# A change to a kernel

A Trainium2 kernel in raw Bass for eight cores. Each change is traced through the code before it is run; then its result is given, and at the end why.

## The inputs

From the reference program:

~~~python
D_MODEL = 1024
BATCH = 8
SEQ = 2048
DEPTH = 4
DEC_BATCH = 128
DEC_SEQ = 4
PAST_LEN = 16384
PAGE_SIZE = 128
N_AB = (DEPTH + 1) // 2
N_C = DEPTH // 2
D_POOL = D_MODEL // 2
POOL_WINDOWS = (2, 4, 8, 16)
N_POOL_GROUPS = len(POOL_WINDOWS)
POOL_GROUP = D_POOL // N_POOL_GROUPS
POOL_HIST = max(POOL_WINDOWS) - 1
D_GMLP = D_MODEL // 2
GMLP_CHUNK = 128
H_GMLP = 4
GMLP_HEAD = D_GMLP // H_GMLP
D_IN_AB = D_POOL + 2 * D_GMLP
D_MIX_AB = D_POOL + D_GMLP
D_CONV = D_MODEL
CONV_WIDTH = 31
CONV_HIST = CONV_WIDTH - 1
D_FF = 4 * D_MODEL
EPS = 1e-6
kernel_name = 'pool_gmlp_conformer_hybrid_step'
def setup_inputs(seed: int = 0) -> dict:
    key = jax.random.key(seed)
    ks = jax.random.split(key, 24)
    f32 = jnp.float32
    def nrm(k, shape, s):
        return s * jax.random.normal(k, shape, f32)
    return {
        'x_prompt': nrm(ks[0], (BATCH, SEQ, D_MODEL), 1.0),
        'x_sample': nrm(ks[1], (DEC_BATCH, DEC_SEQ, D_MODEL), 1.0),
        'state_pool': nrm(ks[2], (N_AB, DEC_BATCH, POOL_HIST, D_POOL), 1.0),
        'state_conv': nrm(ks[3], (N_C, DEC_BATCH, CONV_HIST, D_CONV), 0.5),
        'norm_mix': 1.0 + nrm(ks[4], (DEPTH, D_MODEL), 0.02),
        'norm_ffn': 1.0 + nrm(ks[5], (DEPTH, D_MODEL), 0.02),
        'norm_final': 1.0 + nrm(ks[6], (D_MODEL,), 0.02),
        'ab_w_in': nrm(ks[7], (N_AB, D_MODEL, D_IN_AB), D_MODEL ** -0.5),
        'ab_pool_w': nrm(ks[8], (N_AB, N_POOL_GROUPS, POOL_GROUP, POOL_GROUP), POOL_GROUP ** -0.5),
        'ab_pool_scale': 1.0 + nrm(ks[9], (N_AB, D_POOL), 0.02),
        'ab_ln_g': 1.0 + nrm(ks[10], (N_AB, D_GMLP), 0.02),
        'ab_ln_b': nrm(ks[11], (N_AB, D_GMLP), 0.02),
        'ab_ws': nrm(ks[12], (N_AB, H_GMLP, GMLP_CHUNK, GMLP_CHUNK), GMLP_CHUNK ** -0.5),
        'ab_bs': 1.0 + nrm(ks[13], (N_AB, H_GMLP, GMLP_CHUNK), 0.02),
        'ab_w_out': nrm(ks[14], (N_AB, D_MIX_AB, D_MODEL), D_MIX_AB ** -0.5),
        'c_w_pw1': nrm(ks[15], (N_C, D_MODEL, 2 * D_CONV), D_MODEL ** -0.5),
        'c_w_dw': nrm(ks[16], (N_C, CONV_WIDTH, D_CONV), CONV_WIDTH ** -0.5),
        'c_b_dw': nrm(ks[17], (N_C, D_CONV), 0.02),
        'c_ln_g': 1.0 + nrm(ks[18], (N_C, D_CONV), 0.02),
        'c_ln_b': nrm(ks[19], (N_C, D_CONV), 0.02),
        'c_w_pw2': nrm(ks[20], (N_C, D_CONV, D_MODEL), D_CONV ** -0.5),
        'ffn_w1': nrm(ks[21], (DEPTH, D_MODEL, D_FF), D_MODEL ** -0.5),
        'ffn_w2': nrm(ks[22], (DEPTH, D_FF, D_MODEL), D_FF ** -0.5),
    }
~~~

## The kernel

This version passes the check below. Parts that the changes do not touch are left out, as marked.

~~~python
import itertools
import numpy as np
import concourse.bass as bass
import concourse.mybir as mybir
from concourse.bass_utils import run_bass_kernel_spmd
F32 = mybir.dt.float32
BF16 = mybir.dt.bfloat16
AF = mybir.ActivationFunctionType
ALU = mybir.AluOpType
NCORES = 8
D = 1024
SEQ = 2048
NS = 64
NSEQ = 16
NTOK = SEQ + NS
# ... lines 16 to 18 left out
SLOT = 16384
NB = 32
# ... lines 21 to 26 left out
PC_PSCALE = 72
PC_BDW = 80
PC_LNG = 144
PC_LNB = 208
PC_ABG = 272
PC_N = 280
class Sched:
    def __init__(self, nc):
        self.nc = nc
        self.eng = dict(pe=nc.tensor, act=nc.scalar, dve=nc.vector, pool=nc.gpsimd, sp=nc.sync)
# ... lines 37 to 45 left out
    def _sem(self, src):
        if src not in self.sems:
            self.sems[src] = self.nc.alloc_semaphore("s_" + src)
            self.cnt[src] = 0
        return self.sems[src]
    def place(self, key, space, lo, n, group=None):
# ... lines 52 to 56 left out
        for k, (sp, a, b, g) in self.range.items():
# ... lines 58 to 74 left out
    def _wait(self, e, need):
        for s, c in need.items():
# ... lines 77 to 80 left out
            self.eng[e].wait_ge(self.sems[s], c)
# ... lines 82 to 90 left out
    def op(self, e, reads, writes, fn, after=()):
        self._wait(e, self._deps(reads, list(writes) + list(after)))
        ins = fn(self.eng[e])
        self.cnt[e] += 1
        ins.then_inc(self.sems[e], 1)
        self._commit([(e, self.cnt[e])], reads, writes)
    def dma(self, q, stream, reads, writes, fn, after=()):
# ... lines 98 to 104 left out
        for st, ins in zip(itertools.cycle(names), fn(turns)):
# ... lines 106 to 108 left out
    def final_wait(self, e="sp"):
# ... lines 110 to 113 left out
    def dma_start(self, **kw):
        return next(self.next).dma_start(**kw)
class Tl:
    def __init__(self, x0, n, sample=False):
        self.x0, self.n, self.sample = x0, n, sample
        self.blocks = ["s"] if sample else list(range(x0 // 256, (x0 + n) // 256))
    def xk(self, c=None):
        cs = range(8) if c is None else [c]
        return [("X", b, cc) for b in self.blocks for cc in cs]
    def ak(self, c=None):
        cs = range(8) if c is None else [c]
        return [("A", b, cc) for b in self.blocks for cc in cs]
def build_program(depth_run=DEPTH):
# ... lines 127 to 163 left out
    S = Sched(nc)
    def sb(name, shape, dt=F32):
        return nc.alloc_sbuf_tensor(name, list(shape), dt)
    X = sb("X", [128, 8, NTOK])
    A = sb("A", [128, 8 * NTOK], BF16)
    def At(tl, c):
        n = NS if tl.sample else 512
        lo = tl.x0 // 512 * 4096 + c * n + tl.x0 % 512
        return A[:, lo:lo + tl.n]
    ring = sb("ring", [128, 2, SLOT], BF16)
    pcols = sb("pcols_sb", [128, PC_N])
    ones_b = sb("ones_b", [128, 128], BF16)
    mask4 = sb("mask4_sb", [128, 32, 4], BF16)
    blk4 = sb("blk4_sb", [128, 128], BF16)
    eps_t = sb("eps_t", [128, 1])
    WORKB = 43520
    work = sb("work", [128, WORKB], mybir.dt.uint8)
    psum = nc.alloc_psum_tensor("psum", [128, 8, 512], F32)
# ... lines 182 to 193 left out
    def wbuf(key, off, shape, dt, subs=None, group=None):
# ... lines 195 to 206 left out
    bank_ctr = [0]
    def bank():
        b = bank_ctr[0] % 8
        bank_ctr[0] += 1
        return b
# ... lines 212 to 214 left out
    XT512 = [Tl(512 * t, 512) for t in range(4)] + [Tl(SEQ, NS, sample=True)]
# ... lines 216 to 222 left out
        out.append(e.dma_start(out=pcols[:], in_=pcols_d))
# ... lines 224 to 248 left out
    def load_unit(parts):
# ... lines 250 to 252 left out
        for j in range(NPART):
            st = "d_w%d_%d" % (s, j)
            S._sem(st)
            if j < len(parts):
# ... lines 257 to 262 left out
                nc.gpsimd.dma_start(out=dst, in_=src).then_inc(S.sems[st], 16)
# ... lines 264 to 270 left out
    def norm_apply(tl, rstd, gidx, dst_fn, dst_keys_fn, rkey, chunks=range(8)):
# ... lines 272 to 282 left out
            def mm(e, o=o, b=b):
                for k in range(8):
                    ins = e.matmul(psum[:, b, :n], lhsT=w[:, k, o * 128:(o + 1) * 128], rhs=At(tl, k),
                                   start=(k == 0), stop=(k == 7))
                return ins
# ... lines 288 to 302 left out
    def ffn_layer(layer, next_unit_loader, last, pre_slots, tail=None, late=None, ready=1):
        hid0 = wbuf(("hid", 0), 16384, [8, 512], BF16, 8)
        hid1 = wbuf(("hid", 1), 24576, [8, 512], BF16, 8)
        sq = wbuf(("f_sq",), 32768, [8, 256], BF16)
        rt = wbuf(("f_rt",), 36864, [256], F32)
# ... lines 308 to 314 left out
        def H(q, tl, slot, hooks=None):
# ... lines 316 to 323 left out
                def mm(e, j=j, b=b):
                    for k in range(8):
                        ins = e.matmul(psum[:, b, :n], lhsT=w1[:, k, j * 128:(j + 1) * 128],
                                       rhs=At(tl, k), start=(k == 0), stop=(k == 7))
                    return ins
# ... lines 329 to 336 left out
        def O(tl, slot, hb, hooks=None, lo=0, n=None):
# ... lines 338 to 345 left out
                def mm(e, o=o, b=b):
                    for j in range(8):
                        ins = e.matmul(psum[:, b, :n], lhsT=w2[:, j, o * 128:(o + 1) * 128], rhs=hids[hb][:, j, lo:lo + n],
                                       start=(j == 0), stop=(j == 7))
                    return ins
# ... lines 351 to 357 left out
        for q in range(4):
# ... lines 359 to 361 left out
            for ti, tl in enumerate(tiles):
                hooks = None
                if q == 0:
                    def n_sq(st):
                        S.op("act", st.xk(), [("f_sq",)],
                             lambda e: e.activation(out=sq[:, :, :st.n], in_=X[:, :, st.x0:st.x0 + st.n], func=AF.Square))
                    def n_mid(st):
                        n_ = st.n
                        b = bank()
                        def mm(e):
                            for c in range(8):
                                ins = e.matmul(psum[:, b, :n_], lhsT=ones_b[:], rhs=sq[:, c, :n_], start=(c == 0),
                                               stop=(c == 7))
                            return ins
                        S.op("pe", [("f_sq",), ("ones",)], [("ps", b)], mm)
                        S.op("act", [("ps", b), ("eps",)], [("f_rt",)],
                             lambda e: e.activation(out=rt[:, :n_], in_=psum[:, b, :n_], func=AF.Sqrt, scale=1.0 / D,
                                                    bias=eps_t[:, 0:1]))
                        S.op("dve", [("f_rt",)], [("f_rstd",)], lambda e: e.reciprocal(out=rstd[:, :n_], in_=rt[:, :n_]))
                    def n_app(st, chunks):
                        norm_apply(st, rstd, PC_NFFN + layer * 8,
                                   lambda c: At(st, c), lambda c: st.ak(c), rkey=("f_rstd",), chunks=chunks)
                    def subs_of(tn):
                        return [tn] if tn.sample else [XT256[tn.x0 // 256], XT256[tn.x0 // 256 + 1]]
                    if ready <= ti + 1 < len(tiles):
# ... lines 387 to 398 stand in the diff
                    hooks = final_pieces(tiles[ti - 2], sq, rt, rstd)
                hb = H(q, tl, slots[q], hooks)
                if pend is not None:
                    O(*pend, hooks=tail[ti - 2][1] if q == 3 and ti in (2, 3) and tail is not None else None)
# ... lines 403 to 424 left out
    invcnt = wbuf(("abp", 4), 8448, [4, 16], F32)
# ... lines 426 to 442 left out
    def ab_derive():
# ... lines 444 to 455 left out
        def mm(e):
            for hd in range(4):
                for lb in (lb_hi, lb_lo):
                    ins = e.matmul(psum[:, b, hd * 128:hd * 128 + 128], lhsT=lb[:, hd * 128:hd * 128 + 128],
                                   rhs=wmT[:, hd, :], start=(lb is lb_hi), stop=(lb is lb_lo), skip_group_check=True)
            return ins
        S.op("pe", [("lb_hi",), ("lb_lo",), ("wmT",)], [("ps", b)], mm)
# ... lines 463 to 473 stand in the diff
        def mms(hf):
            if hf == 0:
                got.append(bank())
            b = got[0]
            def mm(e):
                for c in range(4):
                    ins = e.matmul(psum[:, b, :n], lhsT=ones_b[:], rhs=sq[:, c, :n], start=(hf == 0 and c == 0),
                                   stop=(hf == 1 and c == 3), skip_group_check=True)
                return ins
            S.op("pe", [("a_sq",), ("ones",)] + ([("ps", b)] if hf else []), [("ps", b)], mm)
        def root():
            b = got[0]
            S.op("act", [("ps", b), ("eps",)], [("a_rt",)],
                 lambda e: e.activation(out=rt[:, :n], in_=psum[:, b, :n], func=AF.Sqrt, scale=1.0 / D,
                                        bias=eps_t[:, 0:1]))
        def recip():
            S.op("dve", [("a_rt",)], [("a_rt",)], lambda e: e.reciprocal(out=rt[:, :n], in_=rt[:, :n]))
        def app(chunks):
            norm_apply(tl, rt, gidx, lambda c: At(tl, c), lambda c: tl.ak(c), rkey=("a_rt",), chunks=chunks)
        return [lambda: sqr(0), lambda: (mms(0), sqr(1)), lambda: mms(1), root, recip,
                lambda: app(range(0, 4)), lambda: app(range(4, 8))]
    def ab_first(layer):
        out = []
        for tl in XT512[:2]:
            p = ab_norm(tl, PC_NMIX + layer * 8)
            out.append(({1: p[0], 3: p[1], 5: (lambda p=p: [f() for f in p[2:5]]), 7: p[5]}, {3: p[6]}))
        return out
    def ab_layer(i, layer, s_in, s_out):
        o = 14848
        a_ext, _ = wview(o, [4, 15 + 512], F32)
# ... lines 504 to 513 stand in the diff
        st6 = wbuf(("st6",), o, [4, 6], F32, 4)
        mv = wbuf(("mv",), o + 96, [4, 2], F32, 4)
        vr = wbuf(("vr",), o + 128, [4], F32)
        vr_s = wbuf(("vr_s",), o + 144, [1], F32)
# ... lines 518 to 525 stand in the diff
            ap = ring[:, s_, lo:lo + nb_ // 2]
            ap = ap.bitcast(F32) if dt == F32 else ap
            base = 2 * (s_ * SLOT + lo)
            if subs is None:
# ... lines 530 to 536 left out
        as_ext = rbuf(("as", s_in), s_in, 12800, [4, NSEQ, 19], F32, 4).rearrange("p (c s l) -> p c s l", c=4, l=19)
# ... lines 538 to 543 left out
        SMP = XT512[4]
# ... lines 545 to 554 left out
            def mm(e):
                for k in range(8):
                    ins = e.matmul(psum[:m, b, :], lhsT=At(tl, k)[:, sbk * 128:sbk * 128 + m], rhs=w_in[:, k, 1024:1536],
                                   start=(k == 0), stop=(k == 7))
                return ins
# ... lines 560 to 592 left out
            def mm(e):
                for k in range(8):
                    ins = e.matmul(psum[:, b, :n], lhsT=w_in[:, k, c * 128:(c + 1) * 128], rhs=At(tl, k),
                                   start=(k == 0), stop=(k == 7))
                return ins
# ... lines 598 to 607 left out
        def u_mm(tl, c):
            n = tl.n
            b = bank()
            def mm(e):
                for k in range(8):
                    ins = e.matmul(psum[:, b, :n], lhsT=w_in[:, k, 512 + c * 128:512 + (c + 1) * 128], rhs=At(tl, k),
                                   start=(k == 0), stop=(k == 7))
                return ins
# ... lines 616 to 651 stand in the diff
            if tl.sample:
                S.dma("sp", "d_st", [("a_cmp", c) for c in range(4)], [], lambda e: [
                    e.dma_start(out=nps_new[i].rearrange("(c p) t -> p c t", p=128), in_=a_cmp[:, :, :])])
            elif tl.x0 + tl.n == SEQ:
# ... lines 656 to 661 left out
        def pm(tl):
            n = tl.n
            for g in range(4):
                b = bank()
                src, key = (pooled_s[:, g, :], ("pooled_s", g)) if tl.sample else (pooled[:, g, :], ("pooled", g))
# ... lines 667 to 671 left out
        def gate(tl):
            n = tl.n
            for hd in range(4):
# ... lines 675 to 686 left out
                if tl.sample:
                    tv, tk = tmp_s.rearrange("p (s j) -> p s j", j=4), ("tmp_s", s_in)
                    pv = psum[:, b, :n].rearrange("p (s j) -> p s j", j=4)
                    bias = gbias[:, hd, 0:4].unsqueeze(1).to_broadcast([128, NSEQ, 4])
                    t1, uu, ku = tmp_s, u_s[:, hd, :], ("u_s", s_in, hd)
                else:
                    tv, tk = vf[:, hd, :].rearrange("p (k t) -> p k t", t=128), ("vf", s_out, hd)
                    pv = psum[:, b, :].rearrange("p (k t) -> p k t", t=128)
                    bias = gbias[:, hd, :].unsqueeze(1).to_broadcast([128, 4, 128])
                    t1, uu, ku = vf[:, hd, :], u[:, hd, :], ("u", s_out, hd)
                S.op("dve", [("ps", b), ("gbias",), ("const",)], [tk],
                     lambda e, tv=tv, pv=pv, bias=bias, g_=g_: e.scalar_tensor_tensor(
                         out=tv, in0=pv, scalar=pcols[:, g_:g_ + 1], in1=bias, op0=ALU.mult, op1=ALU.add))
                S.op("dve", [tk, ku], tl.ak(4 + hd),
                     lambda e, t1=t1, uu=uu, hd=hd: e.tensor_tensor(out=At(tl, 4 + hd), in0=t1, in1=uu, op=ALU.mult))
        def z(tl, extra, pooled_of=None):
            def at(k_):
                for fn_ in extra.get(k_, ()):
# ... lines 705 to 710 stand in the diff
            for c in range(4):
                at("a%d" % c)
                a_mm(tl, c)
# ... lines 714 to 719 stand in the diff
                u_mm(tl, c)
            at("end")
        def with_norm(p):
            return {"v0": p[:1], "v2": p[1:2], "a1": p[2:5], "w": p[5:6], "end": p[6:7]}
# ... lines 724 to 732 left out
        T = XT512
        gm = PC_NMIX + layer * 8
        def run(pieces):
            for fn_ in pieces:
                fn_()
        gf = PC_NFFN + layer * 8
# ... lines 739 to 746 stand in the diff
            z(T[1], {"a2": p[:1], "u0": p[1:2], "u2": p[2:5], "end": p[5:]}, T[0])
        else:
            norms = [ab_norm(T[2], gm), ab_norm(T[3], gm), ab_norm(T[0], gf), ab_norm(T[1], gf)]
            z(T[0], with_norm(norms[0]))
            gate(T[0])
            z(T[1], with_norm(norms[1]), T[0])
        run(ab_norm(SMP, gm))
        proj_out(T[0], s_out, 0)
        gate(T[1])
# ... lines 756 to 777 stand in the diff
        def sqr(j):
            if j < len(subs):
                st = subs[j]
                S.op("act", st.xk(), [("c_sq",)],
                     lambda e: e.activation(out=sq[:, :, :ns], in_=X[:, :, st.x0:st.x0 + ns], func=AF.Square))
        def mms(j):
            if j >= len(subs):
                return
            if j == 0:
                got.append(bank())
            b = got[0]
            def mm(e):
                for c in range(8):
                    ins = e.matmul(psum[:, b, j * 256:j * 256 + ns], lhsT=ones_b[:], rhs=sq[:, c, :ns], start=(c == 0),
                                   stop=(c == 7))
                return ins
# ... lines 794 to 807 stand in the diff
        return [lambda: sqr(0), lambda: (mms(0), sqr(1)), lambda: (mms(1), fin())] + [
            lambda c=c: app(range(c, c + 2)) for c in (0, 2, 4, 6)]
# ... lines 810 to 815 left out
    def c_layer(i, layer, s_in, unit):
        oth = 1 - s_in
        hs = c_h()
# ... lines 819 to 824 left out
        for k_ in [("gp", "z"), ("gp", 0), ("gp", 1)]:
# ... lines 826 to 832 left out
        for k_, lo, n_ in (("h_s", 14336, 512), ("stg_s", 14848, 512), ("gl", 15360, 1024)):
# ... lines 834 to 836 left out
        mean = wbuf(("mean",), 18432, [256], F32)
        var = wbuf(("var",), 19456, [256], F32)
        csv = wbuf(("csv",), 20480, [NB, NSEQ], F32)
        ms = wbuf(("ms",), 22528, [NSEQ], F32)
        vs = wbuf(("vs",), 22592, [NSEQ], F32)
        s_b = wbuf(("s_b",), 22784, [512], BF16)
        s_q = wbuf(("s_q",), 23808, [512], BF16)
        lod_s = wbuf(("lod_s",), 22784, [8, NS], BF16)
        sqb = [wbuf(("sqb", j), 32512 + 512 * j, [256], BF16) for j in range(2)]
        cvb = [wbuf(("cvb", j), 33536 + 512 * j, [256], BF16) for j in range(2)]
        wP = wbuf(("wP",), 40960, [NB, ND, 4], BF16)
# ... lines 848 to 855 stand in the diff
        for s_ in range(2):
            for b_ in range(NB):
                S.place(("cv", s_, b_), "ring", s_ * 2 * SLOT + b_ * 1024, 1024)
        w2 = wbuf(("wpw2",), 0, [8, D], BF16)
# ... lines 860 to 863 left out
        def shuffle_in(cg):
            gp = gluP.rearrange("p (c i) s -> p c i s", i=4)
# ... lines 866 to 877 left out
        def build(blk):
            j = blk % 3
            S.op("dve", [("blk",), ("wP",)], [("dg", j)],
                 lambda e: e.tensor_tensor(out=dgs[j], in0=mask4[:].unsqueeze(1).to_broadcast([128, ND, 32, 4]),
                                           in1=wP[:, blk].unsqueeze(2).to_broadcast([128, ND, 32, 4]), op=ALU.mult))
# ... lines 883 to 904 left out
        def pw1_tile(t, extra, sample):
            tl = XT512[t]
            h = hs[t % 2]
            hk = [("h", t % 2, c) for c in range(8)] + slot_keys(s_in)
# ... lines 909 to 916 stand in the diff
                        for k in range(8):
                            ins = e.matmul(psum[:, b, :], lhsT=w1[:, k, o + c * 128:o + (c + 1) * 128],
# ... lines 919 to 942 left out
        def cvk(h, blk):
            return ("cv", slots[h], pos(blk))
        def pos(blk):
            return blk % 4 * 8 + blk // 4
        def pc(base, blk):
            c = base + i * NB + blk
            return pcols[:, c:c + 1]
        PS1, PS2, PSS = 5, 6, 7
        def conv(h, after=None):
            def stats(blk):
                j = blk % 2
                def mm(e):
                    e.matmul(psum[:, PS1, 0:256], lhsT=blk4[:], rhs=cvb[j], start=(blk == 0), stop=(blk == NB - 1),
                             skip_group_check=True)
                    return e.matmul(psum[:, PS2, 0:256], lhsT=blk4[:], rhs=sqb[j], start=(blk == 0),
                                    stop=(blk == NB - 1), skip_group_check=True)
# ... lines 959 to 993 left out
        def ln_stats(mean, var, km, kv, k1, k2, ap1, ap2):
# ... lines 995 to 997 left out
            S.op("dve", [k2, kv], [kv],
                 lambda e: e.scalar_tensor_tensor(out=var, in0=ap2, scalar=1.0 / D, in1=var, op0=ALU.mult,
                                                  op1=ALU.subtract))
            S.op("act", [kv, ("eps",)], [kv],
                 lambda e: e.activation(out=var, in_=var, func=AF.Sqrt, bias=eps_t[:, 0:1]))
        def ln_recip(var, kv):
# ... lines 1004 to 1021 stand in the diff
                     lambda e, x=x: e.activation(out=los[h][:, pos(x), :], in_=cvs[h][:, pos(x), :], func=AF.Silu,
                                                 scale=pc(PC_LNG, x), bias=pc(PC_LNB, x)))
        def ln_out(h, g):
            ks, _ = grp(h, g)
# ... lines 1026 to 1031 stand in the diff
            S.op("dve", [("ps", PSS), ("const",)], [("csv",)],
# ... lines 1033 to 1041 stand in the diff
                        ins = e.matmul(psum[:, b, 16 * x:16 * x + 16], lhsT=blk4[:], rhs=src[:, 16 * blk:16 * blk + 16],
                                       start=(blk == 0), stop=(blk == NB - 1), skip_group_check=True)
                return ins
            S.op("pe", [("s_b",), ("s_q",), ("blk",)], [("ps", b)], mm)
            ln_stats(ms, vs, ("ms",), ("vs",), ("ps", b), ("ps", b), psum[:, b, 0:16], psum[:, b, 16:32])
            ln_recip(vs, ("vs",))
        def smp_norm():
# ... lines 1049 to 1052 left out
        def smp_gain():
            for base, op in ((PC_LNG, ALU.mult), (PC_LNB, ALU.add)):
                S.op("dve", [("csv",), ("const",)], [("csv",)],
                     lambda e, base=base, op=op: e.tensor_tensor(out=csv, in0=csv, in1=bc(base), op=op))
        def smp_out():
# ... lines 1058 to 1065 left out
        def ffn_norm(st):
            got = []
            def sqr(hf):
                S.op("act", st.xk(), [("g_sq",)],
                     lambda e: e.activation(out=sq_f, in_=X[:, 4 * hf:4 * hf + 4, st.x0:st.x0 + 256], func=AF.Square))
            def mms(hf):
# ... lines 1072 to 1074 left out
                def mm(e):
                    for c in range(4):
                        ins = e.matmul(psum[:, b, :256], lhsT=ones_b[:], rhs=sq_f[:, c, :], start=(hf == 0 and c == 0),
                                       stop=(hf == 1 and c == 3), skip_group_check=True)
                    return ins
# ... lines 1080 to 1085 left out
            def app(chunks):
                norm_apply(st, rt_f, PC_NFFN + layer * 8, lambda c: At(st, c), lambda c: st.ak(c), rkey=("g_rt",),
                           chunks=chunks)
            return [lambda: sqr(0), lambda: (mms(0), sqr(1)), lambda: (mms(1), fin()), lambda: app(range(0, 3)),
                    lambda: app(range(3, 6)), lambda: app(range(6, 8))]
        def proj(t, extra):
# ... lines 1092 to 1098 stand in the diff
                    for k in range(8):
                        ins = e.matmul(psum[:, b, :n], lhsT=w2[:, k, o * 128:(o + 1) * 128], rhs=src[:, k],
                                       start=(k == 0), stop=(k == 7))
                    return ins
# ... lines 1103 to 1109 left out
        def spread(*lists):
            out = {}
            for start, pieces in lists:
                for j, fn_ in enumerate(pieces):
                    out.setdefault(start + j, []).append(fn_)
            return out
# ... lines 1116 to 1125 stand in the diff
        S.op("pool", [("gp", 0), ("gp", 1)], [("gp", "z")],
             lambda e: e.tensor_copy(gluP[:, :, 0:8], gluP[:, :, 256:264]))
        ln_recip(var, ("var",))
        for g in range(4):
            ln_sub(0, g, "pool")
        def mul(h, g):
# ... lines 1132 to 1145 stand in the diff
        pre = []
# ... lines 1147 to 1159 stand in the diff
        load_ffn(pre[0], 1, unit(0))
        s1 = load_ffn(None, 0, unit(1))
# ... lines 1162 to 1176 left out
    def final_pieces(tl, sq, rt, rstd):
        subs = [tl] if tl.n <= 256 else [XT256[tl.x0 // 256], XT256[tl.x0 // 256 + 1]]
        got = {}
        def sqr(st):
            S.op("act", st.xk(), [("f_sq",)],
                 lambda e: e.activation(out=sq[:, :, :st.n], in_=X[:, :, st.x0:st.x0 + st.n], func=AF.Square))
# ... lines 1183 to 1185 left out
            def mm(e):
                for c in range(8):
                    ins = e.matmul(psum[:, b, :n], lhsT=ones_b[:], rhs=sq[:, c, :n], start=(c == 0), stop=(c == 7))
                return ins
# ... lines 1190 to 1193 left out
        def app(st, c0):
# ... lines 1195 to 1204 left out
        if len(subs) == 1:
            return {0: lambda: sqr(a), 1: lambda: root(a), 2: lambda: app(a, 0), 3: lambda: app(a, 4)}
        b_ = subs[1]
        return {0: lambda: sqr(a), 2: lambda: root(a), 3: lambda: (app(a, 0), sqr(b_)), 4: lambda: app(a, 4),
# ... lines 1209 to 1219 stand in the diff
        i = layer // 2
        last = layer == depth_run - 1
        late = None
        if layer % 2 == 0:
            s_out = load_half(w_out_d[i].rearrange("(kc p) n -> p kc n", p=128))
# ... lines 1225 to 1235 left out
        def next_loader(layer=layer):
# ... lines 1237 to 1245 left out
    S.final_wait("sp")
    return nc
_PROGRAM = {}
def _consts():
    s = np.arange(128)
    maskT = (s[:, None] <= s[None, :]).astype(np.float32)
    q = np.arange(64)
# ... lines 1253 to 1259 stand in the diff
    lead = v.shape[:-1]
    C = v.shape[-1] // 128
    return np.moveaxis(v.reshape(*lead, C, 128), -1, 0).reshape(128, -1)
def kernel(x_prompt, x_sample, state_pool, state_conv, norm_mix, norm_ffn, norm_final,
# ... lines 1264 to 1267 left out
    maskT, bd, inv = _consts()
# ... lines 1269 to 1296 left out
        sp = state_pool[:, c * NSEQ:(c + 1) * NSEQ]
# ... lines 1298 to 1322 left out
        return np.concatenate(outs, axis=1)
# ... lines 1324 to 1331 left out
~~~

## The check

Each version is built for the chip and then run in the instruction-level simulator with its race detector on. The run must end, and the outputs must be finite and agree with the reference within bounds. A version can fail by a data race, a semaphore race, a deadlock, NaN or inf, wrong values, a read of memory that it has not written, or a refusal by the build. The simulator fills memory that was never written with NaN and refuses most reads of bytes that still belong to an earlier tile. The race detector takes semaphore waits and drains, with what follows from them, as order. Queue order serves between TensorE's matmuls and transposes, except in the row-tile case below; on another engine it does not order a compute instruction's write after an earlier compute instruction's read, whatever the distance. It also counts as data races, when nothing orders them, two engines on one PSUM bank and 32-partition quadrant, reads included; two matmuls from different row tiles of one tiling mode into one bank and quadrant; and two Pool instructions in which different Q7 cores both read or both write the same 16 partitions, the cores being counted from each operand's start partition. A wait on an engine's compute instruction covers its earlier compute instructions. Most reads of SBUF or PSUM bytes last written under another tensor's name are refused, padding included.

## Change 1, to the kernel above

~~~diff
--- before.py
+++ after.py
@@ -387,12 +387,19 @@
                         sb_ = subs_of(tiles[ti + 1])
                         two = len(sb_) > 1
                         n_sq(sb_[0])
-                        hooks = {1: (lambda sb_=sb_: n_mid(sb_[0])),
-                                 2: (lambda sb_=sb_: n_app(sb_[0], range(0, 4))),
-                                 3: (lambda sb_=sb_, two=two: (n_app(sb_[0], range(4, 8)), n_sq(sb_[1]) if two else None)),
-                                 5: (lambda sb_=sb_, two=two: n_mid(sb_[1]) if two else None),
-                                 6: (lambda sb_=sb_, two=two: n_app(sb_[1], range(0, 4)) if two else None),
-                                 7: (lambda sb_=sb_, two=two: n_app(sb_[1], range(4, 8)) if two else None)}
+                        if ti == 0 and two:
+                            hooks = {1: (lambda sb_=sb_: (n_mid(sb_[0]), n_sq(sb_[1]))),
+                                     2: (lambda sb_=sb_: n_app(sb_[0], range(8))),
+                                     3: (lambda sb_=sb_: n_mid(sb_[1])),
+                                     4: (lambda sb_=sb_: n_app(sb_[1], range(0, 4))),
+                                     5: (lambda sb_=sb_: n_app(sb_[1], range(4, 8)))}
+                        else:
+                            hooks = {1: (lambda sb_=sb_: n_mid(sb_[0])),
+                                     2: (lambda sb_=sb_: n_app(sb_[0], range(0, 4))),
+                                     3: (lambda sb_=sb_, two=two: (n_app(sb_[0], range(4, 8)), n_sq(sb_[1]) if two else None)),
+                                     5: (lambda sb_=sb_, two=two: n_mid(sb_[1]) if two else None),
+                                     6: (lambda sb_=sb_, two=two: n_app(sb_[1], range(0, 4)) if two else None),
+                                     7: (lambda sb_=sb_, two=two: n_app(sb_[1], range(4, 8)) if two else None)}
                 if q == 3 and tail is not None and ti in (2, 3):
                     hooks = tail[ti - 2][0]
                 if q == 3 and last and ti >= 2:
@@ -463,11 +470,35 @@
         S.op("dve", [("ps", b), ("gbias",)], [("gbias",)],
              lambda e: e.tensor_tensor(out=gbias, in0=psum[:, b, :].rearrange("p (h t) -> p h t", t=128), in1=gbias,
                                        op=ALU.add))
+    def ab_norm_256(tl, gidx, rt):
+        sq = wview(8704, [8, 256], BF16)[0]
+        got = []
+        def sqr():
+            S.op("act", tl.xk(), [("a_sq",)],
+                 lambda e: e.activation(out=sq, in_=X[:, :, tl.x0:tl.x0 + 256], func=AF.Square))
+        def mms():
+            b = bank()
+            got.append(b)
+            def mm(e):
+                for c in range(8):
+                    ins = e.matmul(psum[:, b, :256], lhsT=ones_b[:], rhs=sq[:, c, :], start=(c == 0), stop=(c == 7))
+                return ins
+            S.op("pe", [("a_sq",), ("ones",)], [("ps", b)], mm)
+        def root():
+            b = got[0]
+            S.op("act", [("ps", b), ("eps",)], [("a_rt",)],
+                 lambda e: e.activation(out=rt[:, :256], in_=psum[:, b, :256], func=AF.Sqrt, scale=1.0 / D, bias=eps_t[:, 0:1]))
+            S.op("dve", [("a_rt",)], [("a_rt",)], lambda e: e.reciprocal(out=rt[:, :256], in_=rt[:, :256]))
+        def app():
+            norm_apply(tl, rt, gidx, lambda c: At(tl, c), lambda c: tl.ak(c), rkey=("a_rt",))
+        return [sqr, mms, root, app]
     def ab_norm(tl, gidx):
         sq = wbuf(("a_sq",), 8704, [4, 512], BF16)
         rt = wbuf(("a_rt",), 12800, [512], F32)
         n = tl.n
         got = []
+        if n == 256:
+            return ab_norm_256(tl, gidx, rt)
         def sqr(hf):
             S.op("act", tl.xk(), [("a_sq",)],
                  lambda e: e.activation(out=sq[:, :, :n], in_=X[:, hf * 4:hf * 4 + 4, tl.x0:tl.x0 + n], func=AF.Square))
@@ -504,10 +535,10 @@
         for k_ in [("a_halo",)] + [("a_new", c) for c in range(4)]:
             S.place(k_, "W", o, 4 * 527 * 4, "aext")
         o += 4 * 527 * 4
-        pb0 = wbuf(("pbuf", 0), o, [527], F32)
-        pb1 = wbuf(("pbuf", 1), o + 2108, [527], F32)
-        pbs = [pb0, pb1]
-        o += 4216
+        wsum = []
+        for j, (n_, lo) in enumerate(((512, 15), (512, 15), (512, 15), (527, 0), (527, 0))):
+            wsum.append((wbuf(("wsum", j), o, [n_], F32), lo, [("wsum", j)]))
+            o += 4 * n_
         pooled = wbuf(("pooled",), o, [4, 512], BF16, 4)
         vnb = wbuf(("vnb",), o + 4096, [4, 512], BF16, 4)
         o += 8192
@@ -518,8 +549,8 @@
         st6_s = wbuf(("st6_s",), o + 148, [6], F32)
         mv_s = wbuf(("mv_s",), o + 172, [2], F32)
         o += 180
-        pooled_s = wbuf(("pooled_s",), o, [4, NS], BF16, 4)
-        a_cmp = wbuf(("a_cmp",), o + 512, [4, NS], F32, 4)
+        pooled_s = wbuf(("pooled_s",), 7680, [4, NS], BF16, 4)
+        a_cmp = wbuf(("a_cmp",), o, [4, NS], F32, 4)
         def rbuf(key, s_, lo, shape, dt, subs=None):
             n_ = int(np.prod(shape))
             nb_ = n_ * (4 if dt == F32 else 2)
@@ -616,36 +647,41 @@
             S.op("pe", tl.ak() + slot_keys(s_in, 2), [("ps", b)], mm)
             dst, key = (u_s[:, c, :], ("u_s", s_in, c)) if tl.sample else (u[:, c, :], ("u", s_out, c))
             S.op("act", [("ps", b)], [key], lambda e: e.activation(out=dst, in_=psum[:, b, :n], func=AF.Gelu))
+        def a_of(tl, g):
+            if tl.sample:
+                return 19, as_ext[:, g], [("as", s_in, g)]
+            return 15 + tl.n, a_ext[:, g], [("a_halo",), ("a_new", g)]
+        def sums(tl, j):
+            ap, off, k_ = wsum[j]
+            if tl.sample:
+                v = ap[:, 0:NSEQ * 19].rearrange("p (s l) -> p s l", l=19)
+                return lambda lo, hi: v[:, :, lo:hi], k_
+            return lambda lo, hi: ap[:, lo - off:hi - off], k_
         def window(tl, g):
-            n = tl.n
-            w = 2 ** (g + 1)
-            if tl.sample:
-                L, src, rk = 19, as_ext[:, g], [("as", s_in, g)]
-                sl = lambda ap, lo, hi: ap[:, :, lo:hi]
-                bufs = [ap[:, 0:NSEQ * 19].rearrange("p (s l) -> p s l", l=19) for ap in pbs]
-                dst, kd = pooled_s[:, g, :].rearrange("p (s j) -> p s j", j=4), ("pooled_s", g)
-            else:
-                L, src, rk = 15 + n, a_ext[:, g], [("a_halo",), ("a_new", g)]
-                sl = lambda ap, lo, hi: ap[:, lo:hi]
-                bufs = pbs
-                dst, kd = pooled[:, g, :], ("pooled", g)
-            cur, ck, sh = src, rk, 1
-            for step in range(g + 1):
-                to, tk = bufs[step % 2], [("pbuf", step % 2)]
-                lo = 2 * sh - 1
+            L, src, rk = a_of(tl, g)
+            cur = (lambda lo, hi: src[:, :, lo:hi]) if tl.sample else (lambda lo, hi: src[:, lo:hi])
+            ck, sh = rk, 1
+            for step, j in enumerate(((0,), (4, 1), (3, 4, 2), (4, 3, 4, 3))[g]):
+                to, tk = sums(tl, j)
+                lo = 15 if step == g else 2 * sh - 1
                 S.op("pool", ck, tk,
                      lambda e, cur=cur, to=to, sh=sh, lo=lo: e.tensor_tensor(
-                         out=sl(to, lo, L), in0=sl(cur, lo, L), in1=sl(cur, lo - sh, L - sh), op=ALU.add))
+                         out=to(lo, L), in0=cur(lo, L), in1=cur(lo - sh, L - sh), op=ALU.add))
                 cur, ck, sh = to, tk, 2 * sh
-            lo = 31 if tl.x0 == 0 else 15
-            S.op("pool", ck, ck,
-                 lambda e: e.tensor_scalar(out=sl(cur, lo, L), in0=sl(cur, lo, L), scalar1=1.0 / w, scalar2=None,
-                                           op0=ALU.mult))
             if tl.x0 == 0:
                 S.op("pool", ck + ABP[4:], ck,
-                     lambda e: e.tensor_tensor(out=cur[:, 15:31], in0=cur[:, 15:31], in1=invcnt[:, g, :], op=ALU.mult))
-            S.op("pool", ck + rk, [kd],
-                 lambda e: e.tensor_tensor(out=dst, in0=sl(cur, 15, L), in1=sl(src, 15, L), op=ALU.subtract))
+                     lambda e: e.tensor_tensor(out=cur(15, 31), in0=cur(15, 31), in1=invcnt[:, g, :], op=ALU.mult))
+        def means(tl):
+            for g in range(4):
+                L, src, rk = a_of(tl, g)
+                cur, ck = sums(tl, g)
+                if tl.sample:
+                    tok, dst, kd = src[:, :, 15:L], pooled_s[:, g, :].rearrange("p (s j) -> p s j", j=4), ("pooled_s", g)
+                else:
+                    tok, dst, kd = src[:, 15:L], pooled[:, g, :], ("pooled", g)
+                S.op("dve", ck + rk, [kd],
+                     lambda e, cur=cur, L=L, tok=tok, dst=dst, g=g: e.scalar_tensor_tensor(
+                         out=dst, in0=cur(15, L), scalar=0.5 ** (g + 1), in1=tok, op0=ALU.mult, op1=ALU.subtract))
         def windows(tl):
             for g in range(4):
                 window(tl, g)
@@ -705,6 +741,8 @@
                     fn_()
             for sbk in range(4):
                 at("v%d" % sbk)
+                if pooled_of and sbk == 3 and tl is not T[3]:
+                    means(pooled_of)
                 v_mm(tl, sbk, 128)
             v_root(tl)
             v_norm(tl)
@@ -714,6 +752,8 @@
             if pooled_of:
                 pm(pooled_of)
             at("w")
+            if tl is T[3]:
+                means(SMP)
             windows(tl)
             for c in range(4):
                 at("u%d" % c)
@@ -739,8 +779,9 @@
         if layer == 0:
             run(ab_norm(XT256[0], gm))
             n1 = [ab_norm(XT256[j], gm) for j in (1, 2, 3)]
-            z(T[0], {"v2": n1[0], "a2": n1[1][:2], "u0": n1[1][2:] + n1[2][:2], "u2": n1[2][2:]})
-            ab_derive()
+            run(n1[0][:3])
+            z(T[0], {"v0": n1[0][3:], "a0": n1[1][:1], "a1": n1[1][1:3] + n1[2][:0], "a2": n1[1][3:],
+                     "w": [ab_derive] + n1[2][:1], "u1": n1[2][1:]})
             gate(T[0])
             norms = [None, ab_norm(T[2], gm), ab_norm(T[3], gm), ab_norm(T[0], gf)]
             p = norms[1]
@@ -756,22 +797,25 @@
         z(T[2], with_norm(norms[2]), T[1])
         proj_out(T[1], s_out, 0)
         gate(T[2])
+        means(T[2])
         z_sample()
         z(T[3], with_norm(norms[3]), T[2])
         proj_out(T[2], s_out, 0)
         gate(T[3])
         gate(SMP)
         pm(SMP)
+        proj_out(SMP, s_out, 0)
+        means(T[3])
         pm(T[3])
-        proj_out(SMP, s_out, 0)
         proj_out(T[3], s_out, 0)
     def qs(ap):
         return ap.rearrange("p (s q) -> p q s", q=4)
     def c_h():
         return [wbuf(("h", 0), 0, [8, 512], BF16, 8), wbuf(("h", 1), 8192, [8, 512], BF16, 8)]
-    def c_norm_pieces(layer, tl, dst, dkeys):
+    def c_norm_pieces(layer, tl, dst, dkeys, second=False):
         sq = wbuf(("c_sq",), 32768, [8, 256], BF16)
-        rt = wbuf(("c_rt",), 36864, [512], F32)
+        kr = ("c_rt2",) if second else ("c_rt",)
+        rt = wbuf(kr, 34560 if second else 36864, [512], F32)
         subs = [tl] if tl.sample else [XT256[tl.x0 // 256], XT256[tl.x0 // 256 + 1]]
         n, ns = tl.n, min(256, tl.n)
         got = []
@@ -794,14 +838,14 @@
             S.op("pe", [("c_sq",), ("ones",)], [("ps", b)], mm)
         def fin():
             b = got[0]
-            S.op("act", [("ps", b), ("eps",)], [("c_rt",)],
+            S.op("act", [("ps", b), ("eps",)], [kr],
                  lambda e: e.activation(out=rt[:, :n], in_=psum[:, b, :n], func=AF.Sqrt, scale=1.0 / D,
                                         bias=eps_t[:, 0:1]))
-            S.op("dve", [("c_rt",)], [("c_rt",)], lambda e: e.reciprocal(out=rt[:, :n], in_=rt[:, :n]))
+            S.op("dve", [kr], [kr], lambda e: e.reciprocal(out=rt[:, :n], in_=rt[:, :n]))
         def app(chunks):
             for c in chunks:
                 g = PC_NMIX + layer * 8 + c
-                S.op("dve", tl.xk(c) + [("c_rt",), ("const",)], [dkeys[c]],
+                S.op("dve", tl.xk(c) + [kr, ("const",)], [dkeys[c]],
                      lambda e, c=c, g=g: e.scalar_tensor_tensor(
                          out=dst[:, c, :n].rearrange("p (q s) -> p q s", q=4), in0=qs(X[:, c, tl.x0:tl.x0 + n]),
                          scalar=pcols[:, g:g + 1], in1=qs(rt[:, :n]), op0=ALU.mult, op1=ALU.mult))
@@ -848,8 +892,9 @@
         lods = [ap.rearrange("p (c r s) -> p c r s", c=8, r=4) for ap in (A[:, LOD:LOD + 8192], ring[:, oth, 8192:16384])]
         for g in range(4):
             S.place(("lod", 0, g), "A", 2 * LOD, 16384, "lod")
-            S.place(("lod", 1, oth, g), "ring", 2 * (oth * SLOT + 8192), 16384, "lod")
-        lodk = lambda h, g: ("lod", 0, g) if h == 0 else ("lod", 1, oth, g)
+            for r0 in (0, 128):
+                S.place(("lod", 1, oth, g, r0), "ring", 2 * (oth * SLOT + 8192), 16384, "lod")
+        lodk = lambda h, g: ("lod", 0, g)
         slots = [oth, s_in]
         cvs = [ring[:, s_, :].bitcast(F32).rearrange("p (b s) -> p b s", s=256) for s_ in slots]
         los = [ring[:, s_, :].rearrange("p (b s) -> p b s", s=512)[:, :, 0:256] for s_ in slots]
@@ -909,8 +954,6 @@
             for c in range(8):
                 for fn_ in extra.get(c, ()):
                     fn_()
-                if (t, c) in ((2, 2), (2, 5), (3, 3)):
-                    bank_ctr[0] += 2
                 b1, b2 = bank(), bank()
                 def mm(e, c=c, b1=b1, b2=b2):
                     for b, o in ((b2, 1024), (b1, 0)):
@@ -1004,18 +1047,21 @@
             S.op("dve", [kv], [kv], lambda e: e.reciprocal(out=var, in_=var))
         def ln_begin(h):
             ln_stats(mean, var, ("mean",), ("var",), ("ps", PS1), ("ps", PS2), psum[:, PS1, 0:256], psum[:, PS2, 0:256])
+        ALL = (0, 256)
         def grp(h, g):
-            ks = [cvk(h, x) for x in range(g, NB, 4)]
-            return ks, cvs[h][:, 8 * g:8 * g + 8, :]
-        def ln_sub(h, g, eng="dve"):
+            return [cvk(h, x) for x in range(g, NB, 4)], cvs[h][:, 8 * g:8 * g + 8, :]
+        def over(ap, r):
+            return ap[:, r[0]:r[1]].unsqueeze(1).to_broadcast([128, 8, r[1] - r[0]])
+        def ln_sub(h, g, eng="dve", r=ALL):
             ks, v = grp(h, g)
+            v = v[:, :, r[0]:r[1]]
             S.op(eng, ks + [("mean",)], ks,
-                 lambda e: e.tensor_tensor(out=v, in0=v, in1=mean.unsqueeze(1).to_broadcast([128, 8, 256]),
-                                           op=ALU.subtract))
-        def ln_mul(h, g):
+                 lambda e: e.tensor_tensor(out=v, in0=v, in1=over(mean, r), op=ALU.subtract))
+        def ln_mul(h, g, r=ALL):
             ks, v = grp(h, g)
+            v = v[:, :, r[0]:r[1]]
             S.op("dve", ks + [("var",)], ks,
-                 lambda e: e.tensor_tensor(out=v, in0=v, in1=var.unsqueeze(1).to_broadcast([128, 8, 256]), op=ALU.mult))
+                 lambda e: e.tensor_tensor(out=v, in0=v, in1=over(var, r), op=ALU.mult))
         def ln_silu(h, g):
             for x in range(g, NB, 4):
                 S.op("act", [cvk(h, x), ("const",)], [cvk(h, x)],
@@ -1026,6 +1072,17 @@
             S.dma("sp", "d_so%d%d" % (h, g), ks, [lodk(h, g)],
                   lambda e: [e.dma_start(out=lods[h][32 * g:32 * g + 32, :, r, :],
                                          in_=los[h][r::4, 8 * g:8 * g + 8, :]) for r in range(4)])
+        lou = wbuf(("lou", 0), 23808, [32, 128], BF16, 4)
+        def ln_silu_part(g, r):
+            for x in range(g, NB, 4):
+                p_ = pos(x) - 8 * g
+                S.op("act", [cvk(1, x), ("const",)], [("lou", 0, g)],
+                     lambda e, x=x, p_=p_: e.activation(out=lou[:, 8 * g + p_, :], in_=cvs[1][:, pos(x), r[0]:r[1]],
+                                                        func=AF.Silu, scale=pc(PC_LNG, x), bias=pc(PC_LNB, x)))
+        def ln_out_part(g, r):
+            S.dma(("sp", "pool"), "d_sp%d" % g, [("lou", 0, g)], [("lod", 1, oth, g, r[0])],
+                  lambda e: [e.dma_start(out=lods[1][32 * g:32 * g + 32, :, ph, r[0]:r[1]],
+                                         in_=lou[ph::4, 8 * g:8 * g + 8, :]) for ph in range(4)])
         bc = lambda base: pcols[:, base + i * NB:base + i * NB + NB].unsqueeze(2).to_broadcast([128, NB, NSEQ])
         flat = lambda ap: ap.rearrange("p b s -> p (b s)")
         def smp_cv():
@@ -1033,9 +1090,9 @@
                  lambda e: e.tensor_tensor(out=csv, in0=psum[:, PSS, :].rearrange("p (b s) -> p b s", s=NSEQ),
                                            in1=bc(PC_BDW), op=ALU.add))
             S.op("act", [("csv",)], [("s_q",)], lambda e: e.activation(out=s_q, in_=flat(csv), func=AF.Square))
-            S.op("dve", [("csv",)], [("s_b",)], lambda e: e.tensor_copy(s_b, flat(csv)))
+            S.op("act", [("csv",)], [("s_b",)], lambda e: e.activation(out=s_b, in_=flat(csv), func=AF.Copy))
         def smp_stats():
-            b = bank()
+            b = PSS
             def mm(e):
                 for x, src in ((0, s_b), (1, s_q)):
                     for blk in range(NB):
@@ -1092,7 +1149,8 @@
             tl = XT512[t]
             n = tl.n
             src = lod_s if tl.sample else lods[t // 2][:, :, :, t % 2 * 128:t % 2 * 128 + 128]
-            sk = [("lod_s",)] if tl.sample else [lodk(t // 2, g) for g in range(4)]
+            sk = ([("lod_s",)] if tl.sample else [("lod", 0, g) for g in range(4)] if t < 2
+                  else [("lod", 1, oth, g, 128 * (t - 2)) for g in range(4)])
             for o in range(8):
                 b = bank()
                 def mm(e, o=o, b=b):
@@ -1116,10 +1174,13 @@
         def hkeys(j):
             return [("h", j, c) for c in range(8)]
         nps = c_norm_pieces(layer, XT512[4], h_s, [("h_s", oth)] * 8)
-        bank_ctr[0] = 5
+        bank_ctr[0] = 4
         pw1_tile(0, spread((1, nps)), False)
-        pw1_tile(1, spread((0, c_norm_pieces(layer, XT512[2], hs[0], hkeys(0))),
-                           (6, [lambda: build(0), lambda: build(1)])), True)
+        n2 = c_norm_pieces(layer, XT512[2], hs[0], hkeys(0))
+        n3 = c_norm_pieces(layer, XT512[3], hs[1], hkeys(1), True)
+        pw1_tile(1, spread((1, n2[:1]), (3, n2[1:3] + [lambda: (n2[3](), n3[0]()), lambda: (n2[4](), n3[1]()),
+                                                       lambda: (n2[5](), n3[2]())]),
+                           (7, n2[6:]), (5, [lambda: build(0), lambda: build(1)])), True)
         conv(0)
         ln_begin(0)
         smp_cv()
@@ -1132,14 +1193,12 @@
             return lambda: ln_mul(h, g)
         def silu(h, g):
             return lambda: ln_silu(h, g)
-        def silu_out(h, g):
-            return lambda: (ln_silu(h, g), ln_out(h, g))
-        n3 = c_norm_pieces(layer, XT512[3], hs[1], hkeys(1))
-        pw1_tile(2, spread((0, n3[:2]), (2, [lambda: (n3[2](), smp_stats())]), (3, [mul(0, 0)]), (4, [silu(0, 0)]),
-                           (4, n3[3:]), (6, [mul(0, 1)]), (7, [silu(0, 1)])), False)
-        pw1_tile(3, spread((0, [smp_norm]), (1, [mul(0, 2), silu(0, 2)]), (3, [smp_gain, mul(0, 3)]),
-                           (5, [lambda: (ln_silu(0, 3), smp_out())]), (6, [lambda: build(0), lambda: build(1)])), False)
-        S.dma("pool", "d_wpw2", [], [("wpw2",)],
+        pw1_tile(2, spread((1, [lambda: (n3[3](), smp_stats()), mul(0, 0), silu(0, 0), mul(0, 1), silu(0, 1), mul(0, 2)]),
+                           (2, n3[4:])), False)
+        pw1_tile(3, spread((0, [silu(0, 2), smp_norm, mul(0, 3), lambda: (smp_gain(), ln_silu(0, 3))]),
+                           (5, [lambda: build(0), lambda: build(1)])), False)
+        smp_out()
+        S.dma("pool", "d_wpw2", [("gp", 1)], [("wpw2",)],
               lambda e: [e.dma_start(out=w2, in_=w_pw2_d[i].rearrange("(kc p) n -> p kc n", p=128))])
         for g in range(4):
             ln_out(0, g)
@@ -1147,13 +1206,13 @@
         conv(1, {8: lambda: pre.append(load_ffn(None, 0, unit(0)))})
         ln_begin(1)
         ln_recip(var, ("var",))
-        def sub(g):
-            return lambda: ln_sub(1, g)
-        def rest(g):
-            return lambda: (ln_mul(1, g), ln_silu(1, g), ln_out(1, g))
-        sub(0)()
-        proj(0, spread((0, [rest(0)]), (2, [sub(1), rest(1)]), (5, [sub(2), rest(2)])))
-        proj(1, spread((0, [sub(3), rest(3)])))
+        def rest(g, r):
+            return lambda: (ln_mul(1, g, r), ln_silu_part(g, r), ln_out_part(g, r))
+        def chain(r):
+            return [f_ for g in range(4) for f_ in (lambda g=g: ln_sub(1, g, "dve", r), rest(g, r))]
+        ca, cb = chain((0, 128)), chain((128, 256))
+        proj(0, spread((0, ca)))
+        proj(1, spread((0, cb)))
         proj(4, {})
         proj(2, spread((0, ffn_norm(XT256[0]))))
         proj(3, spread((0, ffn_norm(XT256[1]))))
@@ -1209,11 +1268,11 @@
                 5: lambda: root(b_), 6: lambda: app(b_, 0), 7: lambda: app(b_, 4)}
     nxt = {}
     load_x(1, XT256[1], [])
+    ab_tables(0)
     nxt[0] = mixer_unit(0)
-    ab_tables(0)
     load_x(2, XT256[2], [])
+    ab_gains(0)
     load_x(3, XT256[3], [])
-    ab_gains(0)
     for t in (2, 3, 4):
         load_x(t + 2, XT512[t], [])
     for layer in range(depth_run):
@@ -1253,7 +1312,7 @@
     bd = ((q[:, None] // 4 == q[None, :] // 4) & (q[:, None] % 4 <= q[None, :] % 4)).astype(np.float32)
     inv = np.zeros((128, 4, 16), np.float32)
     for g, w in enumerate((2, 4, 8, 16)):
-        inv[:, g, :] = 1.0 / np.minimum(np.arange(16) + 1, w)
+        inv[:, g, :] = w / np.minimum(np.arange(16) + 1, w)
     return maskT, bd, inv
 def _col(v):
     v = np.asarray(v, np.float32)
~~~

### Trace

1. The hunks in the diff's order.
 - FFN hooks: a new table for `ti == 0` (f_sq, f_rt, f_rstd).
 - `ab_norm_256`: whole-width norm in a_sq/a_rt, four pieces.
 - `pbuf` becomes five `wsum` buffers. `pooled_s` moves to 7680 and `a_cmp` shifts.
 - `window`/`means`: pool sums are kept, and DVE scales and subtracts later.
 - `z` and the `ab_layer` body: calls of `means`, `ab_derive` and the norm pieces are re-placed.
 - `c_norm_pieces`: second root buffer `c_rt2` at 34560.
 - lod keys are split by column half. The `bank_ctr` skips go.
 - LN on column ranges, with `lou` at 23808 and DMA streams `d_sp%d`.
 - `smp_cv` copy moves to ACT; `smp_stats` uses bank 7.
 - `c_layer` schedule, initial load order, and the `inv` table.

2. FFN hooks. Hook 1 runs `n_mid(sb_[0])`, then `n_sq(sb_[1])`. Does the second square overwrite f_sq before the ones-matmul reads it? `n_mid` lists ("f_sq",) as a read on PE, so the ACT write waits. Hook 2 applies all eight chunks from f_rstd; hook 3 rewrites f_rstd and its DVE op follows those applies under the same key. Hooks 4 and 5 finish chunks 0-3 and 4-7, before tile 1's H. Closed.

3. `ab_norm_256`. sq is [8,256] bf16 = 4096 bytes at 8704, the placed a_sq range (4×512×2). The return comes after `rt` is bound, and rt uses 1024 of 2048 bytes. Pieces: n1[0][:3] then "v0" gives sqr, mms, root, app before the first `v_mm` of T[0], whose tokens 256..511 are XT256[1]. n1[1]: a0 sqr, a1 mms and root, a2 app. n1[2]: w sqr, u1 the rest. Each finishes with a_rt before the next root, and mms and root run together, so no bank is held through a rotation. XT256[2] and [3] are complete before z(T[1]). Closed.

4. Space in work: 14848 + 8432 = 23280. wsum adds 3×2048 + 2×2108 = 10360, giving 33640. pooled and vnb give 41832, +180 = 42012, a_cmp +1024 = 43036, under 43520. pooled_s takes 7680..8192, below invcnt at 8448. Which table sits there is in omitted lines; the printed lines show no live owner.

5. Window sums. Does each result land in wsum[g] with defined inputs?
 - g=0: (0,), out `to(15,527)` is ap[0:512], from a(15..) and a(14..).
 - g=1: j=4 from lo=1, then j=1 from 15, reading 4 at 15 and 13.
 - g=2: j=3 from 1, j=4 from 3, j=2 from 15, reading 15 and 11.
 - g=3: 4 from 1, 3 from 3, 4 from 7, 3 from 15, reading 15 and 7.
 Every read starts at or above the written start. Results are in 0, 1, 2, 3, as `sums(tl, g)` expects. g=3 uses only 3 and 4, so 0..2 survive. For the sample, 16×19 = 304 columns fit in 512. Closed.

6. Scale: the old first sixteen used 1/min; the new ones use w/min times 0.5^(g+1) = 1/min. Others get 1/w. The pool multiply at x0 == 0 touches 15..31 only. The DVE op has two SBUF inputs starting at partition 0 and a bf16 output, so the Trainium skill's different-quadrant hazard on VectorE does not arise. Values agree.

7. Are the sums and a_ext tokens still there when `means` runs? means(T[0]) is at v3 of z(T[1]), before its `a_mm` rewrites a_new and before windows(T[1]). means(T[1]) is likewise in z(T[2]). means(T[2]) precedes z_sample; in z(T[3]) the `tl is not T[3]` test skips a repeat, and means(SMP) runs at "w" before windows(T[3]). means(T[3]) precedes pm(T[3]). The halo is columns 0..14, while means reads 15 up. pm(T[1]) follows means(T[1]) in the same z, and pm(SMP) follows means(SMP). Each buffer is read in time.

8. `ab_derive` now runs before windows(T[0]) and still before gate(T[0]), the reader of gbias. Its scratch addresses are omitted; keyed placement orders them.

9. `c_rt2`: 34560..36608 lies inside c_sq, 32768..36864. Does a square destroy the root, or the root a square? n2[2] is at c=4, n3[0] at 5, n3[1] at 6, n3[2] at 7. The root is written by `fin` after both n3 matmuls, and no c_sq write follows before n3[3:] in tile 2. conv(0) between writes sqb 32512..33536 and cvb 33536..34560, ending exactly where c_rt2 starts. h[1] is rewritten only during tile 2, which reads h[0]; n3[4:] is done at c=4. Range placement orders the overlap. Closed.

10. Banks: mms(0) and fin of n2 (c 3, 4) and n3 (6, 7) are one c apart, so the printed two banks per c stay under eight. `smp_stats` on bank 7 follows `smp_cv`'s read of it through ("ps", PSS), and its two groups run one after the other; a start clears bits, not data, as the Trainium skill's PSUM page says. Closed.

11. `lou`: 8192 bytes, 23808..32000; s_q lies under it and is dead by then, lod_s ends at 23808. sqb starts at 32512. g rows 8g..8g+8 are 2048 bytes, the sub key ("lou", 0, g). Half a fills it, the four DMAs read it, and half b's Silu waits on them as a write after a read. Shapes match: lou[ph::4, 8g:8g+8, :] and the lod slice are both [32, 8, 128].

12. Could `d_sp%d` be a semaphore race? Half b's DMAs depend on ACT's write, which waited for all of half a's reads, so increments of the two halves never mix. proj(2) waits on keys r0 = 0 and proj(3) on 128, matching `128 * (t - 2)`. proj(0) and proj(1) use ("lod", 0, g), written by ln_out(0, g). chain has eight pieces per range, placed at o = 0..7. Closed.

13. Schedule of `c_layer`: mul(0,0) to mul(0,2) and silus in tile 2, silu(0,2), smp_norm, mul(0,3), smp_gain in tile 3; smp_out and ln_out(0) follow. smp_stats precedes smp_norm. The wpw2 load, over h, waits for its readers by range.

14. No fault follows from the printed lines. The riskiest new access is c_rt2 inside c_sq across conv(0), closed by `fin` after the last square and by cvb ending at 34560. What remains is pooled_s at 7680, whose neighbours are not visible. The forecast is that the version passes.

Verdict before the run: it passes the check (chance of passing: 78 in 100).

### Result

The version passed the check. It also gave the right result on a Trainium2 chip.

## Why change 1 passed

A near version was refused by the build:

~~~text
ValueError: I-302: Engine Pool is invalid for TensorScalarPtr instruction. Must be DVE. A scalar_tensor_tensor runs only on the Vector engine (DVE), and the compiler refuses the program. Use nc.vector.scalar_tensor_tensor
  line 683, in windows: window(tl, g)
  line 678, in window: S.op("pool", ck + rk, [kd],
  line 93, in op: ins = fn(self.eng[e])
  line 679, in <lambda>: lambda e: e.scalar_tensor_tensor(out=dv, in0=sl(cur, lo, L), scalar=1.0 / w, in1=sl(src, lo, L),
~~~

From that version to this one (the hunks that bear on the fault; one other is left out):

~~~diff
--- before.py
+++ after.py
@@ -536,8 +536,8 @@
             S.place(k_, "W", o, 4 * 527 * 4, "aext")
         o += 4 * 527 * 4
-        pb0 = wbuf(("pbuf", 0), o, [527], F32)
-        pb1 = wbuf(("pbuf", 1), o + 2108, [527], F32)
-        pbs = [pb0, pb1]
-        o += 4216
+        wsum = []
+        for j, (n_, lo) in enumerate(((512, 15), (512, 15), (512, 15), (527, 0), (527, 0))):
+            wsum.append((wbuf(("wsum", j), o, [n_], F32), lo, [("wsum", j)]))
+            o += 4 * n_
         pooled = wbuf(("pooled",), o, [4, 512], BF16, 4)
         vnb = wbuf(("vnb",), o + 4096, [4, 512], BF16, 4)
@@ -648,35 +648,39 @@
             dst, key = (u_s[:, c, :], ("u_s", s_in, c)) if tl.sample else (u[:, c, :], ("u", s_out, c))
             S.op("act", [("ps", b)], [key], lambda e: e.activation(out=dst, in_=psum[:, b, :n], func=AF.Gelu))
+        def a_of(tl, g):
+            if tl.sample:
+                return 19, as_ext[:, g], [("as", s_in, g)]
+            return 15 + tl.n, a_ext[:, g], [("a_halo",), ("a_new", g)]
+        def sums(tl, j):
+            ap, off, k_ = wsum[j]
+            if tl.sample:
+                v = ap[:, 0:NSEQ * 19].rearrange("p (s l) -> p s l", l=19)
+                return lambda lo, hi: v[:, :, lo:hi], k_
+            return lambda lo, hi: ap[:, lo - off:hi - off], k_
         def window(tl, g):
-            n = tl.n
-            w = 2 ** (g + 1)
-            if tl.sample:
-                L, src, rk = 19, as_ext[:, g], [("as", s_in, g)]
-                sl = lambda ap, lo, hi: ap[:, :, lo:hi]
-                bufs = [ap[:, 0:NSEQ * 19].rearrange("p (s l) -> p s l", l=19) for ap in pbs]
-                dst, kd = pooled_s[:, g, :].rearrange("p (s j) -> p s j", j=4), ("pooled_s", g)
-            else:
-                L, src, rk = 15 + n, a_ext[:, g], [("a_halo",), ("a_new", g)]
-                sl = lambda ap, lo, hi: ap[:, lo:hi]
-                bufs = pbs
-                dst, kd = pooled[:, g, :], ("pooled", g)
-            cur, ck, sh = src, rk, 1
-            for step in range(g + 1):
-                to, tk = bufs[step % 2], [("pbuf", step % 2)]
-                lo = 2 * sh - 1
+            L, src, rk = a_of(tl, g)
+            cur = (lambda lo, hi: src[:, :, lo:hi]) if tl.sample else (lambda lo, hi: src[:, lo:hi])
+            ck, sh = rk, 1
+            for step, j in enumerate(((0,), (4, 1), (3, 4, 2), (4, 3, 4, 3))[g]):
+                to, tk = sums(tl, j)
+                lo = 15 if step == g else 2 * sh - 1
                 S.op("pool", ck, tk,
                      lambda e, cur=cur, to=to, sh=sh, lo=lo: e.tensor_tensor(
-                         out=sl(to, lo, L), in0=sl(cur, lo, L), in1=sl(cur, lo - sh, L - sh), op=ALU.add))
+                         out=to(lo, L), in0=cur(lo, L), in1=cur(lo - sh, L - sh), op=ALU.add))
                 cur, ck, sh = to, tk, 2 * sh
-            lo = 31 if tl.x0 == 0 else 15
             if tl.x0 == 0:
                 S.op("pool", ck + ABP[4:], ck,
-                     lambda e: e.tensor_tensor(out=cur[:, 15:31], in0=cur[:, 15:31], in1=invcnt[:, g, :], op=ALU.mult))
-                S.op("pool", ck + rk, [kd],
-                     lambda e: e.tensor_tensor(out=dst[:, 0:16], in0=cur[:, 15:31], in1=src[:, 15:31], op=ALU.subtract))
-            dv = sl(dst, lo - 15, L - 15)
-            S.op("pool", ck + rk, [kd],
-                 lambda e: e.scalar_tensor_tensor(out=dv, in0=sl(cur, lo, L), scalar=1.0 / w, in1=sl(src, lo, L),
-                                                  op0=ALU.mult, op1=ALU.subtract))
+                     lambda e: e.tensor_tensor(out=cur(15, 31), in0=cur(15, 31), in1=invcnt[:, g, :], op=ALU.mult))
+        def means(tl):
+            for g in range(4):
+                L, src, rk = a_of(tl, g)
+                cur, ck = sums(tl, g)
+                if tl.sample:
+                    tok, dst, kd = src[:, :, 15:L], pooled_s[:, g, :].rearrange("p (s j) -> p s j", j=4), ("pooled_s", g)
+                else:
+                    tok, dst, kd = src[:, 15:L], pooled[:, g, :], ("pooled", g)
+                S.op("dve", ck + rk, [kd],
+                     lambda e, cur=cur, L=L, tok=tok, dst=dst, g=g: e.scalar_tensor_tensor(
+                         out=dst, in0=cur(15, L), scalar=0.5 ** (g + 1), in1=tok, op0=ALU.mult, op1=ALU.subtract))
         def windows(tl):
             for g in range(4):
@@ -738,4 +742,6 @@
             for sbk in range(4):
                 at("v%d" % sbk)
+                if pooled_of and sbk == 3 and tl is not T[3]:
+                    means(pooled_of)
                 v_mm(tl, sbk, 128)
             v_root(tl)
@@ -747,4 +753,6 @@
                 pm(pooled_of)
             at("w")
+            if tl is T[3]:
+                means(SMP)
             windows(tl)
             for c in range(4):
@@ -790,4 +798,5 @@
         proj_out(T[1], s_out, 0)
         gate(T[2])
+        means(T[2])
         z_sample()
         z(T[3], with_norm(norms[3]), T[2])
@@ -797,4 +806,5 @@
         pm(SMP)
         proj_out(SMP, s_out, 0)
+        means(T[3])
         pm(T[3])
         proj_out(T[3], s_out, 0)
@@ -1303,5 +1313,5 @@
     inv = np.zeros((128, 4, 16), np.float32)
     for g, w in enumerate((2, 4, 8, 16)):
-        inv[:, g, :] = 1.0 / np.minimum(np.arange(16) + 1, w)
+        inv[:, g, :] = w / np.minimum(np.arange(16) + 1, w)
     return maskT, bd, inv
 def _col(v):
~~~

The place where this could most easily have broken is the fused scale-and-subtract. The near version issued it as `S.op("pool", ck + rk, [kd], lambda e: e.scalar_tensor_tensor(...))`, and the build refused it: "Must be DVE". The passing version puts the same operation in `means` under `S.op("dve", ck + rk, [kd], ...)`. In the changed window code Pool keeps only `tensor_tensor`. The rule comes from the message.

Moving the op to DVE and delaying it means each group's sum must outlive the other groups' windows. The old pair `pb0`, `pb1` was reused by every group. The table `((0,), (4, 1), (3, 4, 2), (4, 3, 4, 3))[g]` ends in buffers 0, 1, 2 and 3, and group 3 uses only 4 and 3, so all four sums stand when `means` runs. The calls come before the next overwrite: `means(pooled_of)` at `sbk == 3` precedes `a_mm` and `windows(tl)`; `means(T[2])` precedes `z_sample()`; `means(SMP)` precedes `windows(tl)` of `T[3]`.

The value also holds: `w / np.minimum(np.arange(16) + 1, w)` times `0.5 ** (g + 1)` is 1/min for the first sixteen tokens.

The trace in hindsight. The forecast was right. Steps 5 to 7 decided it: buffers, scale and lifetime of the sums. Step 6 noted the DVE op's operands but did not name the engine restriction that the near version met.

Step 4's sums hold: 3×2048 = 6144 and 2×2108 = 4216 do give 10360, and 23280 + 10360 = 33640, so the sum stands; its other totals, 41832, 42012 and 43036, recount too. 

Steps 4 and 8 rested on left-out lines: the owner of 7680 to 8192 and the scratch of `ab_derive`. Step 10 left the bank use of the sample part of `pw1_tile` partly unseen. The pass settles these for the simulator's check.

To carry over. When a fused `scalar_tensor_tensor` replaces Pool work, check that it is issued on DVE; when it is also delayed, check that every buffer it reads survives until its call.
